# A change to a kernel

A Trainium2 kernel in Tile. Each change is traced through the code before it is run; then its result is given, and at the end why.

## The reference

~~~python
import numpy as np
def setup_inputs():
    batch, m, k, n = 16, 512, 1024, 768
    return {
        "x": np.random.randn(batch, m, k).astype(np.float32),
        "weight": np.random.randn(k, n).astype(np.float32),
        "sub_value": np.random.randn(batch, m, n).astype(np.float32),
    }
def reference(x: np.ndarray, weight: np.ndarray, sub_value: np.ndarray) -> np.ndarray:
    return (np.matmul(x, weight) - sub_value).astype(np.float32)
import numpy as _np_drawn
_drawn = setup_inputs
def setup_inputs():
    _np_drawn.random.seed(147538502)
    return _drawn()
~~~

## The kernel

This version passes the check below.

~~~python
from contextlib import ExitStack
import concourse.bass as bass
import concourse.tile as tile
from concourse import bass_utils, mybir
from concourse._compat import with_exitstack
from concourse.ordered_engine_set import OrderedEngineSet
P = 128
Q = 32
F32 = mybir.dt.float32
F16 = mybir.dt.float16
SEGMENTS = [(at, 8) for at in range(0, 64, 8)]
NX, NSO = 16, 32
N16, NXT, NPT, NPO = 4, 4, 2, 3
N16P, NXTP = 2, 1
TA = 2
CA = 2
LEAD_DVE = 7
LEAD_TURN = 5
EARLY = 4
PER = 6
HEAD = 3
ON_DVE = frozenset(range(10, 60, 6))
HEAD_SLOT = None
LOOP = (4, 6, 10)
TRANSFERS = [
    ('x', 0, 1), ('w', 0, 1), ('x', 1, 1), ('w', 1, 1), ('x', 2, 1), ('w', 2, 1),
    ('x', 3, 2), ('w', 3, 1), ('s', 0, 1), ('x', 5, 3), ('s', 1, 3), ('x', 8, 4),
    ('s', 4, 4), ('x', 12, 4), ('s', 8, 8), ('x', 16, 2), ('x', 18, 6), ('s', 16, 8),
    ('x', 24, 8), ('o', 0, 8), ('s', 24, 8), ('x', 32, 8), ('s', 32, 8), ('x', 40, 8),
    ('o', 8, 8), ('o', 16, 8), ('s', 40, 8), ('x', 48, 8), ('s', 48, 8), ('x', 56, 7), ('p', 63, 1),
    ('o', 24, 8), ('o', 32, 8), ('s', 56, 8), ('o', 40, 8), ('o', 48, 8), ('o', 56, 5),
    ('o', 61, 2), ('o', 63, 1),
]
PARTS = (120, 125), (0, 120), (125, 128)
class Queue:
    def __init__(self, nc, engine):
        self.nc, self.engine, self.ops, self.seen = nc, engine, [], {}
    def add(self, make, waits=(), then=None, always=False):
        need = []
        for sem, value in waits:
            if value > 0 and (always or self.seen.get(sem.name, 0) < value):
                self.seen[sem.name] = value
                need.append((sem, value))
        self.ops.append((make, need, then))
    def emit(self, ops, value=lambda sem, v: v, after=lambda sem: None):
        for make, need, then in ops:
            for sem, v in need[:-1]:
                self.engine.wait_ge(sem, value(sem, v))
                after(sem)
            ins = make()
            if need:
                sem, v = need[-1]
                ins.wait_op(sem, value(sem, v), "sem-ge")
                after(sem)
            if then:
                ins.then_inc(*then)
    def emit_loop(self, bodies):
        first, second = bodies[0], bodies[1]
        sems, firsts, steps = {}, {}, {}
        for one in bodies:
            assert [[s.name for s, _ in n] for _, n, _ in one] == [[s.name for s, _ in n] for _, n, _ in first]
        for make, need, then in first:
            for sem, v in need:
                sems[sem.name] = sem
                firsts.setdefault(sem.name, []).append(v)
        later = {}
        for make, need, then in second:
            for sem, v in need:
                later.setdefault(sem.name, []).append(v)
        grow = {s: later[s][0] - firsts[s][0] for s in firsts}
        for n, one in enumerate(bodies):
            at = {s: iter(v) for s, v in firsts.items()}
            for _, need, _ in one:
                for sem, v in need:
                    assert v == next(at[sem.name]) + n * grow[sem.name]
        for s, v in firsts.items():
            steps[s] = [b - a for a, b in zip(v, v[1:] + [v[0] + grow[s]])]
        regs = {s: self.engine.alloc_register(f"at_{s}") for s in sems}
        for s, r in regs.items():
            self.engine.reg_mov(r, firsts[s][0])
        left = {s: iter(v) for s, v in steps.items()}
        def after(sem):
            step = next(left[sem.name])
            if step:
                self.engine.reg_add(regs[sem.name], regs[sem.name], step)
        with self.nc.Fori(0, len(bodies), engines=OrderedEngineSet([self.engine.engine]), head_slot=HEAD_SLOT):
            self.emit(first, value=lambda sem, v: regs[sem.name], after=after)
@with_exitstack
def kernel_body(
    ctx: ExitStack,
    tc: tile.TileContext,
    x: bass.AP,
    weight: bass.AP,
    sub_value: bass.AP,
    out: bass.AP,
):
    nc = tc.nc
    x_flat = x.flatten_outer_dims()
    sub_flat = sub_value.flatten_outer_dims()
    out_flat = out.flatten_outer_dims()
    M_TOT, K = x_flat.shape
    _, N = weight.shape
    n_mt = M_TOT // P
    NS = N // 2
    KW = K // 2
    n_c = KW // P
    def view(flat, at, n):
        first, size = next(one for one in SEGMENTS if one[0] <= at < sum(one))
        assert at + n <= first + size
        rows = flat[first * P : (first + size) * P].rearrange("(p j) c -> p j c", p=P, j=size)
        return rows[:, at - first : at - first + n]
    w_c = weight.rearrange("(c p r) n -> c p r n", p=P, r=2)
    section = ctx.enter_context(ExitStack())
    section.enter_context(tc.tile_critical(no_gpsimd_drain=True))
    def sbuf(name, shape, dtype):
        return ctx.enter_context(nc.sbuf_tensor(name, shape, dtype)).ap()
    def psum(name, shape, dtype):
        return ctx.enter_context(nc.psum_tensor(name, shape, dtype)).ap()
    ident = sbuf("ident", [P, P], F32)
    ones = sbuf("ones", [P, Q], F32)
    along = sbuf("along", [P, Q], F32)
    across = sbuf("across", [P, Q], F32)
    w_sb = sbuf("w_sb", [P, n_c, 2, N], F16)
    x_ring = sbuf("x_ring", [P, NX, K], F32)
    so_ring = sbuf("so_ring", [P, NSO, N], F32)
    x16_b = sbuf("x16_b", [P, N16, K], F16)
    xt_b = sbuf("xt_b", [P, NXT, K], F16)
    x16p_b = sbuf("x16p_b", [P, N16P, 2, K], F16)
    xtp_b = sbuf("xtp_b", [P, NXTP, 2, K], F16)
    idle_w = sbuf("idle_w", [P, P], F16)
    stub = sbuf("stub", [P, 2], F16)
    mark = sbuf("mark", [P, 1], F32)
    idle_x = sbuf("idle_x", [P, 512], F16)
    pt_b = psum("pt_b", [P, NPT, K], F16)
    po_b = psum("po_b", [P, NPO, 2, 512], F32)
    counter = {}
    for name in ("ident", "idle", "w", "cast", "evac", "pair", "turn", "mul", "finish"):
        counter[name] = tc.alloc_semaphore(name)
    so_far = dict.fromkeys(counter, 0)
    def count(name):
        so_far[name] += 1
        return (counter[name], 1)
    sp, pe = Queue(nc, nc.sync), Queue(nc, nc.tensor)
    act, dve, pool = Queue(nc, nc.scalar), Queue(nc, nc.vector), Queue(nc, nc.gpsimd)
    pool.add(lambda: nc.gpsimd.memset(idle_w, 0.0), then=count("idle"))
    pool.add(lambda: nc.gpsimd.memset(idle_x, 0.0), then=count("idle"))
    dve.add(lambda: nc.vector.memset(ones, 1.0), then=count("ident"))
    dve.add(lambda: nc.vector.memset(ident, 0.0), then=count("ident"))
    dve.add(lambda: nc.vector.tensor_tensor_scan(
        out=along, data0=ones, data1=ones, initial=0.0, op0=mybir.AluOpType.mult, op1=mybir.AluOpType.add,
    ), waits=[(counter["ident"], 1)], then=count("ident"))
    dve.add(lambda: nc.vector.transpose(across, along), waits=[(counter["ident"], 3)], then=count("ident"))
    for a in range(P // Q):
        here = slice(a * Q, (a + 1) * Q)
        dve.add(lambda here=here: nc.vector.tensor_tensor(
            out=ident[here, here], in0=along[here], in1=across[here], op=mybir.AluOpType.is_equal,
        ), waits=[(counter["ident"], 4)], then=count("ident"))
    made = so_far["ident"]
    ready = (counter["pair"], counter["evac"])
    def loaded_matmul(out, weights, moving, start, stop):
        with nc.discard():
            full = nc.tensor.matmul(out, weights, moving, start=start, stop=stop).ins
        return nc.tensor.add_instruction(mybir.InstMatmult(
            name=nc.get_next_instruction_name(), engine=full.engine, ins=list(full.ins), outs=list(full.outs),
            start_tensor_calc=full.start_tensor_calc, stop_tensor_calc=full.stop_tensor_calc,
            tile_size=full.tile_size, tile_position=full.tile_position, ldweights=False,
        ))
    landed = {}
    cast_at, evac_at, pair_at, turn_at, mul_at, finish_at, w_at = {}, {}, {}, {}, {}, {}, {}
    slot = {}
    used = dict.fromkeys(("x16", "xt", "x16p", "xtp", "pt", "po"), 0)
    holder = {}
    def take(pool_name, n, mi):
        b = used[pool_name] % n
        used[pool_name] += 1
        slot[pool_name, mi] = b
        before = holder.get((pool_name, b))
        holder[pool_name, b] = mi
        return b, before
    todo = list(TRANSFERS)
    done = {"w": set(), "x": set(), "s": set(), "o": set(), "cast": set(), "finish": set()}
    staged = {}
    lanes = []
    of_x, of_s, of_o = {}, {}, {}
    known = set()
    def lane(tag):
        for one in lanes:
            if one["tags"] <= known:
                break
        else:
            one = {"sem": tc.alloc_semaphore(f"lane{len(lanes)}"), "value": 0, "tags": set()}
            lanes.append(one)
        one["value"] += 16
        one["tags"].add(tag)
        return one["sem"], one["value"]
    def issue():
        nonlocal known
        while todo:
            kind, at, n = todo[0]
            span = set(range(at, at + n))
            old = {t - NX if kind == "x" else t - NSO for t in span}
            need, by = {
                "w": (set(), "o"),
                "x": ({t for t in old if t >= 0}, "cast"),
                "p": ({at - NX}, "cast"),
                "s": ({t for t in old if t >= 0}, "o"),
                "o": (span, "finish"),
            }[kind]
            if not need <= done[by]:
                return
            todo.pop(0)
            done["x" if kind == "p" else kind] |= span
            if kind == "p":
                here, there = x_ring[:, at % NX], view(x_flat, at, 1)[:, 0]
                waits, landed["x", at] = [(counter["cast"], cast_at[at - NX]), *landed["x", at - 1]], []
                for low, high in PARTS:
                    sem = tc.alloc_semaphore(f"part{low}")
                    pool.add(lambda low=low, high=high, here=here, there=there: nc.gpsimd.dma_start(
                        out=here[low:high], in_=there[low:high], max_dma_last_dim=2048,
                    ), waits, (sem, 16))
                    landed["x", at].append((sem, 16))
                continue
            if kind == "w":
                first = NSO - 2 * (n_c - at)
                st = so_ring[:, first : first + 2]
                sem, value = lane((kind, at))
                sp.add(lambda st=st, at=at: nc.sync.dma_start(out=st, in_=w_c[at]), then=(sem, 16))
                for r in range(2):
                    dve.add(
                        lambda at=at, r=r, st=st: nc.vector.tensor_copy(out=w_sb[:, at, r], in_=st[:, r]),
                        waits=[(sem, value)], then=count("w"),
                    )
                    staged[first + r] = so_far["w"]
                w_at[at] = so_far["w"]
                continue
            ring, size, flat = {
                "x": (x_ring, NX, x_flat), "s": (so_ring, NSO, sub_flat), "o": (so_ring, NSO, out_flat)
            }[kind]
            here = ring[:, at % size : at % size + n]
            there = view(flat, at, n)
            waits = []
            if kind == "x" and need:
                waits.append((counter["cast"], max(cast_at[t] for t in need)))
                last = max(need, key=lambda t: cast_at[t])
                known |= {tag for t, tag in of_x.items() if t in cast_at and cast_at[t] <= cast_at[last]}
            if kind == "s":
                for t in need:
                    waits += landed["o", t]
                    known.add(of_o[t])
                for t in span:
                    if t % NSO in staged:
                        waits.append((counter["w"], staged.pop(t % NSO)))
                        known |= {("w", c) for c in w_at if w_at[c] <= waits[-1][1]}
            if kind == "o":
                waits.append((counter["finish"], max(finish_at[t] for t in need)))
                known |= {of_s[t] for t in finish_at if finish_at[t] <= max(finish_at[u] for u in need)}
            sem, value = lane((kind, at))
            for t in span:
                landed[kind, t] = [(sem, value)]
                {"x": of_x, "s": of_s, "o": of_o}[kind][t] = (kind, at)
            if kind == "o":
                here, there = there, here
            sp.add(lambda here=here, there=there: nc.sync.dma_start(out=here, in_=there), waits, (sem, 16))
    def cast(mi):
        assert mi in done["x"]
        done["cast"].add(mi)
        x_in = x_ring[:, mi % NX]
        first = mi - mi % 2
        waits = list(landed["x", mi])
        if first in ON_DVE:
            if mi == first:
                b, before = take("x16p", N16P, mi)
                if before is not None:
                    waits.append((counter["pair"], pair_at[before]))
            to = x16p_b[:, slot["x16p", first], mi - first]
        else:
            b, before = take("x16", N16, mi)
            if before is not None:
                waits.append((counter["turn"], turn_at[before]))
            to = x16_b[:, b]
        act.add(lambda: nc.scalar.copy(out=to, in_=x_in), waits, count("cast"))
        cast_at[mi] = so_far["cast"]
        issue()
    def transposes(mi):
        def one(c):
            def f():
                waits = []
                if c == 0:
                    b, before = take("pt", NPT, mi)
                    waits.append((counter["cast"], cast_at[mi]))
                    if before is not None:
                        waits.append((counter["evac"], evac_at[before]))
                b = slot["pt", mi]
                words = pt_b[:, b].bitcast(F32)[:, c * P : (c + 1) * P]
                from_ = x16_b[:, slot["x16", mi]].bitcast(F32)[:, c * P : (c + 1) * P]
                last = c == n_c - 1
                pe.add(lambda: nc.tensor.transpose(words, from_, ident), waits, count("turn") if last else None)
                if last:
                    turn_at[mi] = so_far["turn"]
                    waits = [(counter["turn"], turn_at[mi])]
                    if mi - mi % 2 == EARLY:
                        if mi == EARLY:
                            take("xtp", NXTP, mi)
                        to = xtp_b[:, slot["xtp", EARLY], mi - EARLY]
                    else:
                        d, before = take("xt", NXT, mi)
                        if before is not None:
                            waits.append((counter["mul"], mul_at[before]))
                        to = xt_b[:, d]
                    act.add(lambda: nc.scalar.copy(out=to, in_=pt_b[:, b]), waits, count("evac"))
                    evac_at[mi] = so_far["evac"]
            return f
        return [one(c) for c in range(n_c)]
    def transposes_dve(mi):
        x16 = x16p_b[:, slot["x16p", mi]].bitcast(F32).rearrange("p j (c q) -> p (j c) q", c=n_c)
        blocks = [(a, b) for a in range(P // Q) for b in range(P // Q)]
        def one(n, a, b):
            def f():
                waits = []
                if n == 0:
                    d, before = take("xtp", NXTP, mi)
                    waits.append((counter["cast"], cast_at[mi + 1]))
                    if before is not None:
                        waits.append((counter["mul"], mul_at[before + 1]))
                xt = xtp_b[:, slot["xtp", mi]].bitcast(F32).rearrange("p j (c m) -> p (j c) m", c=n_c)
                last = n == len(blocks) - 1
                dve.add(lambda: nc.vector.transpose(
                    xt[b * Q : (b + 1) * Q, :, a * Q : (a + 1) * Q],
                    x16[a * Q : (a + 1) * Q, :, b * Q : (b + 1) * Q],
                ), waits, count("pair") if last else None)
                if last:
                    pair_at[mi] = so_far["pair"]
            return f
        return [one(n, a, b) for n, (a, b) in enumerate(blocks)]
    def matmuls(mi, c):
        first = mi - mi % 2
        on_dve = first in ON_DVE or first == EARLY
        waits = []
        if c == 0:
            b, before = take("po", NPO, mi)
            if on_dve:
                waits.append((counter["pair"], pair_at[first]))
            if not on_dve:
                waits.append((counter["evac"], evac_at[mi]))
            elif mi == first:
                waits.append((counter["evac"], evac_at[mi + 1 if mi == EARLY else mi - 1]))
            if before is not None:
                waits.append((counter["finish"], finish_at[before]))
        if mi < HEAD:
            waits.append((counter["w"], w_at[c]))
        xt = xtp_b[:, slot["xtp", first], mi - first] if on_dve else xt_b[:, slot["xt", mi]]
        po = po_b[:, slot["po", mi]]
        for r in range(2):
            weights = xt[:, 2 * P * c + r : 2 * P * (c + 1) : 2]
            pe.add(lambda weights=weights: nc.tensor.ldweights(weights, tile_position=(0, 0)), [w for w in waits if w[0] in ready])
            waits = [w for w in waits if w[0] not in ready]
            for h in range(2):
                last = c == n_c - 1 and r == 1 and h == 1
                pe.add(lambda r=r, h=h, weights=weights: loaded_matmul(
                    po[:, h, :NS],
                    weights,
                    w_sb[:, c, r, h * NS : (h + 1) * NS],
                    start=(c == 0 and r == 0),
                    stop=(c == n_c - 1 and r == 1),
                ), waits, count("mul") if last else None)
                waits = []
        if c == n_c - 1:
            mul_at[mi] = so_far["mul"]
    def finish(mi):
        assert mi in done["s"]
        done["finish"].add(mi)
        o = so_ring[:, mi % NSO].rearrange("p (h n) -> p h n", h=2)
        po = po_b[:, slot["po", mi]]
        dve.add(lambda: nc.vector.tensor_tensor(
            out=o, in0=po[:, :, :NS], in1=o, op=mybir.AluOpType.subtract
        ), [*landed["s", mi], (counter["mul"], mul_at[mi])], count("finish"))
        finish_at[mi] = so_far["finish"]
        issue()
    issue()
    def idle(n):
        pe.add(lambda: nc.tensor.ldweights(idle_w, tile_position=(0, 0)), [(counter["idle"], 2)])
        for _ in range(n):
            pe.add(lambda: loaded_matmul(po_b[:, NPO - 1, 0], idle_w, idle_x, start=True, stop=True))
    def lead(mi):
        return LEAD_DVE if mi - mi % 2 in ON_DVE else TA + CA
    def transpose_tile(mi):
        for f in transposes(mi):
            f()
    idle(13)
    cast(0)
    pe.add(lambda: loaded_matmul(po_b[:, NPO - 1, 0], idle_w, idle_x, start=True, stop=True), [(counter["ident"], made)])
    transpose_tile(0)
    idle(5)
    matmuls(0, 0)
    cast(1)
    transpose_tile(1)
    idle(4)
    matmuls(0, 1)
    matmuls(1, 0)
    matmuls(1, 1)
    cast(2)
    transpose_tile(2)
    idle(3)
    matmuls(0, 2)
    matmuls(1, 2)
    for c in range(3):
        matmuls(2, c)
    cast(3)
    transpose_tile(3)
    for mi in range(HEAD):
        matmuls(mi, 3)
        finish(mi)
    cast(HEAD + 1)
    transpose_tile(HEAD + 1)
    ahead = HEAD + TA
    if EARLY is not None:
        cast(HEAD + 2)
        tr = transposes(HEAD + 2)
        for c in range(n_c):
            matmuls(HEAD, c)
            for f in tr[2 * c : 2 * c + 2] if c < 2 else []:
                f()
        finish(HEAD)
        ahead += 1
    if EARLY is not None:
        pool.add(lambda: nc.gpsimd.memset(mark, 0.0), [(counter["evac"], evac_at[EARLY + 1])], count("pair"))
        pair_at[EARLY] = so_far["pair"]
    for mi in range(ahead, n_mt):
        if mi - lead(mi) <= HEAD:
            cast(mi)
    waiting = []
    marks = {}
    for mi in range(HEAD + (EARLY is not None), n_mt):
        marks[mi] = len(pe.ops)
        if LOOP and mi >= LOOP[0] and (mi - LOOP[0]) % LOOP[1] == 0 and mi <= LOOP[0] + LOOP[1] * LOOP[2]:
            pe.seen.clear()
        t = mi + TA
        tr = transposes(t) if ahead <= t < n_mt and t - t % 2 not in ON_DVE else []
        for c in range(n_c):
            matmuls(mi, c)
            if tr:
                tr[c]()
        for t in range(max(mi, ahead), n_mt + 2 * (EARLY is not None)):
            if t - (lead(t) if t < n_mt else LEAD_DVE) == mi:
                cast(t) if t < n_mt else act.add(
                    lambda t=t: nc.scalar.copy(out=stub[:, t - n_mt : t - n_mt + 1], in_=ident[:, :1]), [(counter["ident"], made)], count("cast")
                )
        finish(mi)
        if mi + LEAD_TURN in ON_DVE:
            waiting += transposes_dve(mi + LEAD_TURN)
        for f in waiting[:PER]:
            f()
        del waiting[:PER]
    assert not todo
    marks[n_mt] = len(pe.ops)
    for q in (sp, pool, act, dve):
        q.emit(q.ops)
    first, size, times = LOOP
    pe.emit(pe.ops[: marks[first]])
    ends = [marks[first + size * n] for n in range(times + 1)]
    pe.emit_loop([pe.ops[a:b] for a, b in zip(ends, ends[1:])])
    pe.emit(pe.ops[ends[-1] :])
    left = [one for one in lanes if not one["tags"] <= known]
    last = next(one for one in left if of_o[n_mt - 1] in one["tags"])
    for one in left:
        if one is not last:
            nc.sync.wait_ge(one["sem"], one["value"])
    section.close()
    with tc.tile_critical(sync_engine=mybir.EngineType.SP, no_gpsimd_drain=True):
        nc.sync.wait_ge(last["sem"], last["value"])
_INS = ['x', 'weight', 'sub_value']
_OUTS = [((16, 512, 768), 'float32')]
def kernel(**inputs):
    import numpy as _np
    import concourse.bacc as _bacc
    import concourse.tile as _tile
    from concourse import mybir as _mybir
    from concourse.bass_utils import run_bass_kernel_spmd as _run
    nc = _bacc.Bacc("TRN2", target_bir_lowering=False, num_devices=1)
    arrays, args = {}, []
    for name in _INS:
        a = _np.ascontiguousarray(inputs[name])
        if a.dtype.kind in "iu":
            a = a.astype(_np.int64)
        arrays[f"in_{name}_dram"] = a
        args.append(nc.dram_tensor(f"in_{name}_dram", a.shape, _mybir.dt.from_np(a.dtype), kind="ExternalInput").ap())
    for i, (shape, dtype) in enumerate(_OUTS):
        dt = _mybir.dt.from_np(_np.dtype(dtype))
        args.append(nc.dram_tensor(f"out_{i}_dram", shape, dt, kind="ExternalOutput").ap())
    with _tile.TileContext(nc) as tc:
        kernel_body(tc, *args)
    r = _run(nc, [arrays], core_ids=[0])
    got = tuple(r.results[0][f"out_{i}_dram"] for i in range(len(_OUTS)))
    return got[0]
~~~

## The check

Each version is built for the chip and then run in the instruction-level simulator with its race detector on. The run must end, and the outputs must be finite and agree with the reference within bounds. A version can fail by a data race, a semaphore race, a deadlock, NaN or inf, wrong values, a read of memory that it has not written, or a refusal by the build. The simulator fills memory that was never written with NaN and refuses most reads of bytes that still belong to an earlier tile. Tile gives a tile its slot at its first write; tiles of one tag take their slots in the order in which the code first writes them, while other ready work may be reordered; a deadlock over slots is found when the kernel is built. The race detector takes semaphore waits and drains, with what follows from them, as order. Queue order serves between TensorE's matmuls and transposes, except in the row-tile case below; on another engine it does not order a compute instruction's write after an earlier compute instruction's read, whatever the distance. It also counts as data races, when nothing orders them, two engines on one PSUM bank and 32-partition quadrant, reads included; two matmuls from different row tiles of one tiling mode into one bank and quadrant; and two Pool instructions in which different Q7 cores both read or both write the same 16 partitions, the cores being counted from each operand's start partition. A wait on an engine's compute instruction covers its earlier compute instructions. Most reads of SBUF or PSUM bytes last written under another tensor's name are refused, padding included.

## Change 1, to the kernel above

~~~diff
--- before.py
+++ after.py
@@ -26,12 +26,12 @@
     ('x', 0, 1), ('w', 0, 1), ('x', 1, 1), ('w', 1, 1), ('x', 2, 1), ('w', 2, 1),
     ('x', 3, 2), ('w', 3, 1), ('s', 0, 1), ('x', 5, 3), ('s', 1, 3), ('x', 8, 4),
     ('s', 4, 4), ('x', 12, 4), ('s', 8, 8), ('x', 16, 2), ('x', 18, 6), ('s', 16, 8),
-    ('x', 24, 8), ('o', 0, 8), ('s', 24, 8), ('x', 32, 8), ('s', 32, 8), ('x', 40, 8),
-    ('o', 8, 8), ('o', 16, 8), ('s', 40, 8), ('x', 48, 8), ('s', 48, 8), ('x', 56, 7), ('p', 63, 1),
+    ('x', 24, 8), ('o', 0, 8), ('s', 24, 8), ('x', 32, 6), ('p', 38, 2), ('s', 32, 8), ('x', 40, 8),
+    ('o', 8, 8), ('o', 16, 8), ('s', 40, 8), ('x', 48, 8), ('s', 48, 8), ('x', 56, 6), ('p', 62, 2),
     ('o', 24, 8), ('o', 32, 8), ('s', 56, 8), ('o', 40, 8), ('o', 48, 8), ('o', 56, 5),
     ('o', 61, 2), ('o', 63, 1),
 ]
-PARTS = (120, 125), (0, 120), (125, 128)
+PARTS = [(j, low, low + 15) for j in range(2) for low in range(0, 120, 15)] + [(j, 120, 128) for j in range(2)]
 class Queue:
     def __init__(self, nc, engine):
         self.nc, self.engine, self.ops, self.seen = nc, engine, [], {}
@@ -198,11 +198,11 @@
         while todo:
             kind, at, n = todo[0]
             span = set(range(at, at + n))
-            old = {t - NX if kind == "x" else t - NSO for t in span}
+            old = {t - NX if kind in "xp" else t - NSO for t in span}
             need, by = {
                 "w": (set(), "o"),
                 "x": ({t for t in old if t >= 0}, "cast"),
-                "p": ({at - NX}, "cast"),
+                "p": (old, "cast"),
                 "s": ({t for t in old if t >= 0}, "o"),
                 "o": (span, "finish"),
             }[kind]
@@ -211,14 +211,18 @@
             todo.pop(0)
             done["x" if kind == "p" else kind] |= span
             if kind == "p":
-                here, there = x_ring[:, at % NX], view(x_flat, at, 1)[:, 0]
-                waits, landed["x", at] = [(counter["cast"], cast_at[at - NX]), *landed["x", at - 1]], []
-                for low, high in PARTS:
-                    sem = tc.alloc_semaphore(f"part{low}")
-                    pool.add(lambda low=low, high=high, here=here, there=there: nc.gpsimd.dma_start(
-                        out=here[low:high], in_=there[low:high], max_dma_last_dim=2048,
+                here, there = x_ring[:, at % NX : at % NX + n], view(x_flat, at, n)
+                waits = [(counter["cast"], max(cast_at[t] for t in old))]
+                if at > NSO + 8:
+                    waits += landed["x", at - 1]
+                for t in span:
+                    landed["x", t] = []
+                for k, (j, low, high) in enumerate(PARTS):
+                    sem = tc.alloc_semaphore(f"part{at}_{k}")
+                    pool.add(lambda j=j, low=low, high=high, here=here, there=there: nc.gpsimd.dma_start(
+                        out=here[low:high, j], in_=there[low:high, j], max_dma_last_dim=2048,
                     ), waits, (sem, 16))
-                    landed["x", at].append((sem, 16))
+                    landed["x", at + j].append((sem, 16))
                 continue
             if kind == "w":
                 first = NSO - 2 * (n_c - at)
~~~

### Trace

1. The hunks in order.
- `TRANSFERS`: `('x', 32, 8)` becomes `('x', 32, 6)` plus `('p', 38, 2)`. `('x', 56, 7), ('p', 63, 1)` becomes `('x', 56, 6), ('p', 62, 2)`. Buffer `x_ring`, slots 6, 7 and 14, 15.
- `PARTS`: triples (j, low, high), 18 pieces per `p` transfer.
- `old`: `kind in "xp"`, so a `p` subtracts `NX`.
- `need` for `p`: the whole of `old`.
- The `p` branch: slices of n tiles, waits on `cast`, a lane wait only if `at > NSO + 8`, and one semaphore per piece.

2. Coverage. `range(0, 120, 15)` gives lows 0, 15, ..., 105, eight pieces ending at 15, ..., 120. `(j, 120, 128)` closes the rest. Per j there are 9 pieces over 128 rows with no gap or overlap; with two j, 18. Tiles 32..37 come from `x`, 38 and 39 from `p`, 40 from the next `x`. Tiles 56..61 come from `x`, 62 and 63 from `p`. No tile is lost or loaded twice.

3. Slices. At 38, `x_ring[:, 38 % 16 : 8]` is slots 6, 7. `view(x_flat, 38, 2)` finds segment (32, 8) and returns `rows[:, 6:8]`. At 62 the slots are 14:16, segment (56, 8), again 6:8. `here[low:high, j]` and `there[low:high, j]` are both [15, 1024], or [8, 1024] for the tail, F32 on both sides, so there is no cast. The lambda binds j, low, high, here and there as defaults, so late binding does no harm. Partition starts such as 15 or 30 are DMA operands, not engine operands; the former pieces already started at 120 and 125, and dim 0 alone steps partitions.

4. Does the Python issue order still run? `todo` blocks at its head. DVE pairs (10, 16, 22, ...) are cast 7 ahead, others 4 ahead. Casts by trip: 16 at mi=9, 17 at 10, 18 at 14, 19 and 22 at 15, 20 and 23 at 16, 21 at 17. `('x', 32, 6)` needs casts 16..21, complete at mi=17; `('p', 38, 2)` has `old` = {22, 23}, already cast, and follows in the same `issue()`. The undivided transfer also became ready at mi=17, so later entries move nowhere. `cast(34)` comes at mi=27, after the load is listed. At the end, casts 40..45 finish at mi=41 (45), with 46 at 39 and 47 at 40, so `('x', 56, 6)` and `('p', 62, 2)` go out together. `assert mi in done["x"]` holds because `done["x" if kind == "p" else kind] |= span` adds both tiles.

5. Write after read on slots 6, 7. The earlier readers are the ACT casts of 22 and 23. The wait is `counter["cast"], max(cast_at[t] for t in old)`; only ACT increments `cast`, and a wait on the later instruction covers earlier ones. The earlier writer, `('x', 18, 6)`, was awaited by those casts, so write after write follows through them. For 62 the wait is the later of casts 46 and 47, with the earlier writer `('x', 40, 8)` awaited likewise.

6. Pieces 2 to 18 carry no wait, as `self.seen` drops it. At 38 there is only one wait, so `need[:-1]` is empty and it sits on the first DMA through `wait_op`; the former code put the cast wait in a separate `wait_ge`. Can a later piece start before it? The Trainium skill's DMA page says DMA engines do not wait on semaphores: the wait happens on the issuing sequencer before dispatch. Pool is FIFO, so piece 2 is dispatched after piece 1's wait was met. No order between the pieces' data is needed, as they write disjoint bytes. The suspicion closes on that.

7. Removed wait: at 38, `if at > NSO + 8` is 38 > 40, false, so the load of 32..37 is no longer awaited. Was it protecting bytes? That load writes slots 0..5, the pieces 6 and 7. Nothing overlaps. At 62, `landed["x", 61]` is the lane of `('x', 56)`. After it no `x` transfer runs, so `known` never gains that tag, and its lane is not incremented again; the wait on Pool meets a single increment sequence.

8. Readers. `landed["x", at + j].append((sem, 16))` gives each tile its own 9 semaphores, and `cast` starts from `list(landed["x", mi])`. For tile 38 that is 9 lane-free waits plus the `turn` wait; `emit` puts all but the last in separate `wait_ge`. Each semaphore belongs to one DMA, so 16 means that piece landed, as the skill states for DMA completion. A 15-row piece still brings the semaphore to 16, whatever its engine count.

9. Next writer of slots 6, 7: `('x', 48, 8)` needs casts 32..39, which include 38 and 39; those awaited all the pieces. The ring is safe.

10. Lane bookkeeping. `of_x` has no entry for 38, 39, 62 or 63. In the `x` branch `cast_at` is looked up for `need`, which exists for these tiles; `known` adds only tags present in `of_x`. Cast 39 is the last of 32..39 and comes after cast 40 (mi=33), so `('x', 40)` is also marked, correctly, since cast 40 awaited its lane. No lane is reused early.

11. PE loop: `emit_loop` asserts uniform waits per six-tile body. Cast order and counts are unchanged, and PE never waits on piece semaphores, so the assertions see the same numbers.

12. Cycles: Pool runs memsets, `mark` (awaiting evac 5), the 38 pieces (cast 23), then the 62 pieces (cast 47 and a lane). ACT reaches cast 38 after cast 23, and cast 62 after 47. SP waits on no piece directly. No cycle appears.

13. Resources. 36 new semaphores replace 3. The nine counters and at most one lane per SP transfer (under 45) bring the kernel's own total below 90, against the 256 on the core, of which some are reserved, with names unique through `part{at}_{k}`. No SBUF is added. Each piece makes a small set of 4 KiB rows, less than the former 120-row piece; 18 pieces are well short of the descriptor concern on the hang page.

14. Weighing. The riskiest new access is the unwaited pieces 2..18 writing slots 6, 7 after casts 22 and 23; Pool's order behind the first piece's `cast` wait closes it. What remains is a small risk of a builder limit on many Pool DMAs, with nothing printed pointing to it. The forecast is a pass.

Verdict before the run: it passes the check (chance of passing: 88 in 100).

### Result

The version passed the check. It also gave the right result on a Trainium2 chip.

## Why change 1 passed

A near version failed with a data race:

~~~text
RaceCondition: Single-core race (core 0)
WRITE(x_ring) without proper synchronization with prior op WRITE(x_ring) that updates lane2 to 32, but this WRITE only waited on lane2 >= 16. Both are SDMA packets (numbered per (queue, engine) ring, over the whole run, in the order their producers registered them): prior is packets on HWDGE queue of SP (qSPDynamicHW) engines 0,1,2,3,4,5,6,7,8,9,10,11,12,13,14,15 (#16 on engine 0); current is packets on SWDGE queue 0 (qPoolDynamic) engines 0,1,2,3,4,5,6,7,8,9,10,11,12,13,14 (#0 on engine 0): different DMA queues, and nothing but a waited semaphore orders packets across queues. Remedy: wait the [cut]
[cut]
~~~

From that version to this one:

~~~diff
--- before.py
+++ after.py
@@ -199,5 +199,5 @@
             kind, at, n = todo[0]
             span = set(range(at, at + n))
-            old = {t - NX if kind == "x" else t - NSO for t in span}
+            old = {t - NX if kind in "xp" else t - NSO for t in span}
             need, by = {
                 "w": (set(), "o"),
~~~

The rule, from the message, is that nothing but a waited semaphore orders packets across DMA queues; the Trainium skill's DMA page likewise names the completion semaphore as the ordering an author has.

The weak place is the `('p', 38, 2)` load into `x_ring` slots 6 and 7, last filled by `('x', 18, 6)` as tiles 22 and 23. `kind in "xp"` makes `old` {22, 23}. The Pool wait is `max(cast_at[t] for t in old)`, the cast of 23. ACT made that cast only after waiting for that load, and a wait on it covers the cast of 22. Both the earlier write and the earlier reads are thus ordered.

In the near version `kind == "x"` sends `p` to `t - NSO`, giving {6, 7}. Pool then waits for the cast of 7. The `lane` rules give `('x', 1, 1)` `lane2` at 16 and `('x', 18, 6)` `lane2` at 32, matching "updates lane2 to 32" against "lane2 >= 16". The SWDGE writer on engines 0 to 14, "#0 on engine 0", fits the first 15-row piece at 38; the message names no transfer, but only `('x', 18, 6)` brings `lane2` to 32, and the pieces at 38 are Pool's first DMAs. The casts of 22 and 23 would be unprotected too (not run alone). With `('p', 62, 2)` the near line gives {30, 31} where 46 and 47 are displaced, but there the lane wait on `('x', 56, 6)`, which SP issues only after cast 45, still puts the load behind casts 46 and 47.

The trace in hindsight. The forecast was right. Step 5 decided it: the wait on the later cast covers both readers and, through them, the earlier load. Step 6 rightly extends it to the pieces that carry no wait of their own.

Step 8 is false in "plus the `turn` wait". Tile 38 takes the `x16` slot of tile 32, and ACT already waited for `turn_at[32]` when it evacuated tile 32, so `Queue.add` drops that wait. Nine piece waits remain, eight of them as separate `wait_ge`.

The result settles the doubt in step 14 about a builder limit, and the chip run shows the right result.

To carry over. When a new transfer kind shares a ring with another, check that the index of the tile it displaces uses that ring's own size, then follow the resulting wait to the last load and last read of the same slots.
